# A change to a kernel

A Trainium2 kernel in raw Bass. Each change is traced through the code before it is run; then its result is given, and at the end why.

## The inputs

From the reference program:

~~~python
D_MODEL = 1024
BATCH = 1
SEQ = 256
DEPTH = 1
HG_HEADS = 8
HG_KEY_DIM = 128
HG_VAL_DIM = D_MODEL // HG_HEADS
HG_KEY = HG_HEADS * HG_KEY_DIM
HG_VAL = HG_HEADS * HG_VAL_DIM
HG_CHUNK = 64
SG_GROUPS = 8
SG_GROUP_DIM = 64
SG_WIDTH = SG_GROUPS * SG_GROUP_DIM
SG_CHUNK = 128
FFN_HIDDEN = ((8 * D_MODEL // 3 + 255) // 256) * 256
PLE_DIM = 256
EPS = 1e-6
IN_SPLITS = (HG_KEY, HG_KEY, HG_KEY, HG_VAL, HG_VAL, SG_WIDTH, SG_WIDTH, D_MODEL, D_MODEL)
N_IN = HG_KEY * 3 + HG_VAL * 2 + SG_WIDTH * 2 + D_MODEL * 2
HEAD_DIM_A = 64
N_HEADS_A = 8
WIDTH_A = N_HEADS_A * HEAD_DIM_A
DILATED_BRANCHES = ((128, 1), (512, 4), (2048, 16))
N_HEADS_B = 8
QK_NOPE_DIM = 64
QK_ROPE_DIM = 32
V_HEAD_DIM = 64
QK_HEAD_DIM_B = QK_NOPE_DIM + QK_ROPE_DIM
Q_LORA_RANK = 768
KV_LORA_RANK = 256
WIDTH_B = N_HEADS_B * V_HEAD_DIM
ROPE_THETA = 10000.0
MIX_WIDTH = WIDTH_A + WIDTH_B
D_FF = 4 * D_MODEL
REL_BUCKETS = 32
REL_MAX_DIST = 2048
Q_BLOCK = 128
IN_WIDTH = sum(IN_SPLITS_2)
def setup_inputs(seed=0):
    out = dict(first_inputs(seed))
    for name, value in second_inputs(seed + 1).items():
        if name != "x":
            out[name + "_2"] = value
    return out
def setup_inputs(seed=0):
    import zlib
    import numpy as np
    out = dict(_drawn_inputs(seed))
    spreads = {}
    factors = {'sg_ln_b': 5.306,
     'norm_mix_g_2': 5.322,
     'qnorm_a_g_2': 8.0,
     'knorm_a_g_2': 8.0,
     'cq_norm_g_2': 8.0,
     'ckv_norm_g_2': 8.0,
     'qnorm_b_g_2': 8.0,
     'knorm_b_g_2': 8.0,
     'norm_ffn_g_2': 5.669}
    for name, (base, spread) in spreads.items():
        noise = np.random.default_rng([zlib.crc32(name.encode()), seed]).standard_normal(out[name].shape)
        drawn = base * np.exp(spread * noise) if base else spread * noise
        out[name] = __import__('jax').numpy.asarray(drawn.astype(out[name].dtype))
    for name, factor in factors.items():
        out[name] = (out[name] * factor).astype(out[name].dtype)
    return out
~~~

## The kernel

This version passes the check below. Parts that the changes do not touch are left out, as marked.

~~~python
from contextlib import ExitStack
import numpy as np
import concourse.bass as bass
from concourse import mybir
F32 = mybir.dt.float32
F32R = mybir.dt.float32r
I32 = mybir.dt.int32
ALU = mybir.AluOpType
ACT = mybir.ActivationFunctionType
AX = mybir.AxisListType.X
P = 128
T = 256
# ... lines 13 to 15 left out
RING = 3
# ... lines 17 to 51 left out
for _name, _n in (("mix_pre", 8), ("gamma", 16), ("hg_norm", 8), ("mix_post", 8), ("ffn_pre", 8),
# ... lines 53 to 84 left out
def fill_counts():
    before, count = [], [0] * RING
    for u in range(UNITS):
        before.append(tuple(count))
        for b in banks_of(u):
            count[b] += 1
    return before
FILLS = fill_counts()
SIGNALS = {
    "sq": dict(n1=4, n2=4, n3=4, n4=4, n5=4, n6=4),
    "st": dict(n1=1, n3=1, n5=1, c=1, n6=1),
    "rx": dict(n1=1, n3=1, n5=1, c=1, n6=1),
# ... lines 97 to 104 stand in the diff
TOKEN = dict(mo=(2, 0, 1, 7), ff=(3, 4, 5, 6), out=(3, 4, 5, 6))
STAGE = dict(mo="n2", ff="n4")
SQUARED = dict(mo=(1, 3, 2, 4), ff=(1, 2, 3, 4))
TILES = {"o": 0, "mo": 2, "ff": 4}
TURNS = {"a": 0, "m": 4, "mo": 8, "ff": 12}
TURNED = dict(mo=(1, 2, 0, 7), ff=(3, 7, 0, 4))
def wide_units():
    units = []
    for j in WIDE1:
        units += [(U_F1 + 3 * j - 1, GATE_BANKS), (U_F1 + 3 * j, UP_BANKS)]
# ... lines 115 to 161 left out
def before(kind, stage):
    stages = list(SIGNALS[kind])
    return sum(SIGNALS[kind][s] for s in stages[:stages.index(stage)])
# ... lines 165 to 176 left out
def build_blocks(nc, w, xT, pT, par, cst, lvl, sgw, sgb, lnr, rel, oneh, maskb, pos, out):
    scratch = nc.dram_tensor("bias_scratch", [HEADS, 512], F32, kind="Internal").ap()
    ctx = ExitStack()
    with ctx:
# ... lines 181 to 183 left out
        def sem(name):
            if name not in sems:
                sems[name] = ctx.enter_context(nc.semaphore(name))
            return sems[name]
        whi = sb("whi", [P, SLOTS, UNIT], F32R)
        with nc.sbuf_tensor("raw", [P, SLOTS, UNIT], F32) as raw:
# ... lines 190 to 192 left out
        xh, xl = xx[:, :, 0, :], xx[:, :, 1, :]
# ... lines 194 to 233 left out
        def col(name, k=0, a=0, b=P):
            return par_s[a:b, PAR[name] + k:PAR[name] + k + 1]
# ... lines 236 to 257 left out
        bout = view(84, 4)
        G = []
        for g in range(2):
            a = 28 * g
            G.append(dict(q=view(a, 4), Q=(view(a + 4, 4), view(a + 8, 4)),
# ... lines 263 to 278 left out
        pT_s = view(80, 2)
# ... lines 280 to 305 left out
        probsT = work[:, 40 * T:46 * T].rearrange("p (n t) -> p n t", t=384)
        cosk, sink, turns = (view(80 + i, 1) for i in range(3))
        krw = work[:, 83 * T:84 * T].rearrange("p (k c) -> p k c", c=32)
        kraw, krt_a, krt_b = (work[:, 85 * T + 64 * i:85 * T + 64 * i + 64].rearrange("p (s c) -> p s c", s=2) for i in range(3))
        ang, red = view(86, 1), view(87, 1)
        maskb_s = view(46, 1)
        oneh_s = view(86, 2, 512)
        bvec = view(80, 2, 512)
        rel_s = view(82, 1)
        block = ctx.enter_context(nc.Block())
# ... lines 316 to 323 stand in the diff
                    sp.dma_start(raw[:, u, cols], w[stored(u)][:, cols]).then_inc(sem(PIECE_SIGNALS[i]), 16)
            for u in range(3, UNITS):
                if u >= SLOTS:
                    sp.wait_ge(sem("unit_used"), u + 1 - SLOTS)
                if by_rows(u):
                    first, half = row_pair(u)
                    for i in range(2):
                        dst = raw[:, u % SLOTS, 1024 * i:1024 * i + 1024].rearrange("p (n c) -> p n c", n=2)
                        src = w[stored(first + i)].rearrange("p (n c) -> p n c", n=2)[:, :, columns(half)]
                        sp.dma_start(dst, src).then_inc(sem(f"raw_in{u % SLOTS}"), 16)
                elif U_UQ <= u < U_WO:
                    rows = part_of(raw, u).rearrange("p (k h c) -> p k h c", h=4, c=96)
                    for h, k, n, v, at in query_runs(u - U_UQ):
                        _, i = query_place(h // 4, k)
                        src = w[stored(U_UQ + v)].rearrange("p (k c) -> p k c", c=P)[:, at:at + n, 0:96]
                        sp.dma_start(rows[:, i:i + n, h % 4, :], src).then_inc(sem(f"raw_in{u % SLOTS}"), 16)
                else:
                    sp.dma_start(raw[:, u % SLOTS, :], w[stored(u)]).then_inc(sem(f"raw_in{u % SLOTS}"), 16)
            for i, (s, m, n, _) in enumerate(OUT_PARTS):
                sp.wait_ge(sem("out_ready"), i + 1)
                ts = slice(s * P, (s + 1) * P)
                sp.dma_start(out[:, m:m + n, ts], x[:, m:m + n, ts]).then_inc(sem("out_sent"), 16)
            sp.wait_ge(sem("out_sent"), 16 * len(OUT_PARTS))
        @block.gpsimd
        def _(pool):
# ... lines 349 to 384 left out
                    keys_update(g, lv)
                    if g == 0 and 3 <= lv <= 6:
                        keep_in_range((lv - 3) // 2, (lv - 3) % 2)
            for g in range(2):
                pool.wait_ge(sem("tile_eps"), TILES["o"] + g + 1)
                nc.gpsimd.tensor_tensor(rs[:, 16 + 8 * g:24 + 8 * g], rs[:, 8 * g:8 * g + 8], half_s[:, 0:1].broadcast_to([P, 8]), ALU.pow)\
                    .then_inc(sem("tile_fac"), 1)
            pool.dma_start(pT_s, pT).then_inc(sem("p_in"), 16)
            def tile_factors(name):
                for t in range(2):
                    pool.wait_ge(sem("tile_eps"), TILES[name] + t + 1)
                    nc.gpsimd.tensor_tensor(fffac[:, t:t + 1], ffvar[:, t:t + 1], half_s[:, 0:1], ALU.pow).then_inc(sem("tile_fac"), 1)
            pool.wait_ge(sem("p_lo"), 1)
            pool.dma_start(oneh_s[0:33, 0, :], oneh).then_inc(sem("rel_in"), 16)
            pool.wait_ge(sem("rel_one"), 1)
            pool.dma_start(rel_s[0:32, 0, 0:HEADS], rel).then_inc(sem("rel_in"), 16)
            tile_factors("mo")
            token_factors(1)
            tile_factors("ff")
            pool.wait_ge(sem("bvec"), 1)
            pool.dma_start(scratch, bvec[0:HEADS, 0, :]).then_inc(sem("scr_out"), 16)
            pool.wait_ge(sem("scr_out"), 16)
            pool.dma_start(bias[:, :, :], bass.AP(scratch.tensor, 0, [[1, P], [512, HEADS], [1, T]])).then_inc(sem("scr_out"), 16)
            pool.dma_start(ang[64:96, 0, :].bitcast(I32), pos[0:1, :].broadcast_to([32, T])).then_inc(sem("p_in"), 16)
            token_factors(2)
# ... lines 410 to 446 left out
        def _(act):
            A = nc.scalar.activation
            def split_hi(u):
                slot = u % SLOTS
                act.wait_ge(sem(f"raw_in{slot}"), raw_count(u))
                hi, full = (part_of(v, u) for v in (whi, raw))
                if u == U_PLE:
                    A(ple_hi, late_blocks(raw), ACT.Copy)
                A(hi, full, ACT.Copy).then_inc(sem("hi_ready"), 1)
# ... lines 456 to 464 left out
            def gained_hi(name, gain, dst, k):
                for t in (2 * k, 2 * k + 1):
                    ins = A(xh[:, dst + t, :], x[:, t, :], ACT.Copy, scale=col(gain, t))
                ins.then_inc(sem("act_hi"), 1)
# ... lines 469 to 473 left out
            def bc_copy(name):
                act.wait_ge(sem("norm_bc"), before("bc", name) + 1)
                A(bcs[:, :], ps[7][:, T:2 * T], ACT.Copy).then_inc(sem("norm_bcs"), 1)
            act.dma_start(par_s[:, :], par).then_inc(sem("par_in"), 16)
            act.wait_ge(sem("warm_set"), 2)
            A(warm[:, :], wtile[:, 0:1], ACT.Copy)
            act.wait_ge(sem("par_in"), 16)
            def first_hi(i):
                u, cols = first_piece(i)
                act.wait_ge(sem(PIECE_SIGNALS[i]), 32 if reused(i) else 16)
                A(whi[:, u, cols], raw[:, u, cols], ACT.Copy).then_inc(sem(split_signal("hi", i)[0]), 1)
            def first_squares(k):
# ... lines 486 to 493 stand in the diff
            split_hi(3)
            act.wait_ge(sem("gam_sub"), 1)
            A(lb[:, 1, :], lb[:, 0, :], ACT.Exp).then_inc(sem("gam_exp"), 1)
            act.wait_ge(sem("half"), 1)
            A(warm[:, :], half_s[:, 0:1], ACT.Gelu)
            act.wait_ge(sem("rtok"), 1)
            for s in range(2):
                evac(U_ZV + s, zv[:, s, :], ACT.Gelu, scale=rtok[:, 0, s:s + 1])
            split_hi(4)
            bc_copy("n1")
# ... lines 504 to 531 left out
            def gate_bounds(u):
# ... lines 533 to 537 left out
                A(K_, K_, ACT.Sigmoid, scale=-1.0).then_inc(sem("z_k"), 1)
                act.wait_ge(sem("lb"), 1)
                act.wait_ge(sem("z_k"), k_index(u) + 1)
                for h in (2 * m, 2 * m + 1):
                    c = 8 * (part - 1) + 4 * g + h
                    A(H["F"][part - 1][:, h, :], H["F"][part - 1][:, h, :], ACT.Identity, scale=lb[:, 2, c:c + 1],
                      bias=lb[:, 0, c:c + 1])
                    ins = A(H["K"][part - 1][:, h, :], H["K"][part - 1][:, h, :], ACT.Copy, scale=lb[:, 2, c:c + 1])
                ins.then_inc(sem("gates"), 1)
            def heads_hi_turned(j):
                act.wait_ge(sem("tile_turned"), TURNS["a"] + j + 1)
                for h in (2 * j, 2 * j + 1):
                    ins = A(xh[:, 8 + h, :], ps[3 + j][:, (h % 2) * T:(h % 2 + 1) * T], ACT.Copy, scale=col("hg_norm", h))
                ins.then_inc(sem("act_hi"), 1)
            for u in range(4, 32):
# ... lines 553 to 563 left out
                if u >= U_GA and u % 2 == 1:
# ... lines 565 to 567 left out
                    for s in range(2):
                        evac(u - 1 + s, dst[:, s, columns(m // 2)], func, scale=rtok[:, 0, s:s + 1])
# ... lines 570 to 590 left out
                        if g == 0:
                            gate_bounds(u)
                elif u < U_GA:
                    if (u - U_ZI) % 2 == 1:
                        filled(u)
                        half = (u - U_ZI) // 2
                        for s in range(2):
                            evac(u - 1 + s, zi[:, s, half * 512:half * 512 + 512], ACT.Copy, scale=rtok[:, 0, s:s + 1])
                    ahead(u)
                for step in behind.get(u, ()):
                    hgrn_act(*step)
                if u == 7:
                    act.wait_ge(sem("b_out"), 1)
                    A(xh[:, 16:20, :], bout, ACT.Copy).then_inc(sem("b_hi"), 1)
            heads_hi_turned(2)
            heads_hi_turned(3)
            def merged_hi(j):
                act.wait_ge(sem("tile_turned"), TURNS["m"] + j + 1)
                A(xh[:, 2 * j:2 * j + 2, :], two(ps[MERGED_BANKS[j]][:, :]), ACT.Copy).then_inc(sem("act_hi"), 1)
            for n in range(2):
                ahead(U_WB + n)
            ahead(U_WA)
            ahead(U_WA + 1)
            merged_hi(0)
            merged_hi(1)
            ahead(U_WA + 2)
            merged_hi(2)
            merged_hi(3)
            ahead(U_WA + 3)
            def tile_square(name, b):
                A(ysq[:, b, :], ps[TOKEN[name][b]][:, :], ACT.Square, accum_out=ffsum[:, b:b + 1]).then_inc(sem("norm_sq"), 1)
            def tile_scaled(name, b):
                act.wait_ge(sem("tile_fac"), TILES[name] + b // 2 + 1)
                A(ytok[:, b // 2, (b % 2) * 512:(b % 2 + 1) * 512], ps[TOKEN[name][b]][:, :], ACT.Copy,
                  scale=fffac[:, b // 2:b // 2 + 1]).then_inc(sem(name + "_act_scaled"), 1)
            act.wait_ge(sem("p_in"), 16)
            A(xh[:, 16:18, :], pT_s, ACT.Copy).then_inc(sem("p_hi"), 1)
            ahead(U_WOUT)
            filled(U_WOUT + 1)
            tile_square("mo", 0)
            tile_square("mo", 2)
            ahead(U_WOUT + 1)
            act.wait_ge(sem("mo_bank"), 1)
            tile_square("mo", 1)
            ahead(U_WOUT + 2)
            filled(U_WOUT + 3)
            tile_square("mo", 3)
            tile_scaled("mo", 2)
            tile_scaled("mo", 3)
            for k in range(4):
                act.wait_ge(sem("mo_x"), 2 * k + 2)
                gained_hi("n3", "ffn_pre", 8, k)
# ... lines 643 to 665 left out
            bc_copy("n3")
# ... lines 667 to 686 left out
            for b in range(4):
# ... lines 688 to 691 left out
                tile_square("ff", b)
            tile_scaled("ff", 1)
            tile_scaled("ff", 3)
            act.wait_ge(sem("ff_bank"), 4)
            A(plx[:, PLE_EARLY:8, :], two(ps[2][:, :]), ACT.Copy).then_inc(sem("ple_copy"), 1)
            for k in range(4):
                act.wait_ge(sem("ff_x"), 2 * k + 2)
                A(xh[:, 2 * k:2 * k + 2, :], x[:, 2 * k:2 * k + 2, :], ACT.Copy).then_inc(sem("act_hi"), 1)
            ahead(U_PG - 1)
            for m in range(4):
# ... lines 702 to 707 left out
                gained_hi("n5", "mix2", 8, m)
# ... lines 709 to 715 left out
            def keys_evac_tok():
                filled(U_KA + 1)
                for t in range(2):
                    A(ka_sq[:, t, :], ps[(U_KA + t) % RING][:, :], ACT.Square, scale=rtok[:, 2, t:t + 1]).then_inc(sem("sa_sq"), 1)
                for t in range(2):
                    evac(U_KA + t, ka_tok[:, t, :], ACT.Copy, scale=rtok[:, 2, t:t + 1])
            def queries_evac_tok():
                filled(U_QA + 1)
                for t in range(2):
                    evac(U_QA + t, qa_tok[:, t, :], ACT.Copy, scale=rtok[:, 2, t:t + 1])
# ... lines 726 to 728 left out
            def rope_keys():
                act.wait_ge(sem("rope_key"), 2)
                for t in range(2):
                    src = ps[5][:, 32 * t:32 * t + 32]
                    A(krt_sq[:, t, :], src, ACT.Square, scale=rtok[:, 2, t:t + 1], accum_out=rs[:, 16 + t:17 + t])
                    ins = A(kraw[:, t, :], src, ACT.Copy, scale=rtok[:, 2, t:t + 1])
                ins.then_inc(sem("krt"), 1)
            def heads_keys(j):
                act.wait_ge(sem("sa_turned"), 1 + j)
                A(ka[:, 2 * j:2 * j + 2, :], two(ps[3 + j][:, :]), ACT.Copy, scale=gqk[:, 0:1]).then_inc(sem("ka_n"), 1)
            def latents_hi(i):
                k = LATENTS[i]
                act.wait_ge(sem("act_y"), before("y", "c") + i + 1)
                A(xh[:, 2 * k:2 * k + 2, :], yc[:, 2 * k:2 * k + 2, :], ACT.Copy).then_inc(sem("act_hi"), 1)
            ahead(U_CQ)
            ahead(U_CQ + 1)
            bc_copy("n5")
# ... lines 746 to 749 left out
            act.wait_ge(sem("norm_bc"), before("bc", "c") + 1)
# ... lines 751 to 775 left out
            def softmax_exp(p, ahead_of_last=None):
# ... lines 777 to 780 left out
                for hh in range(2):
                    for s in range(2):
# ... lines 783 to 786 left out
                        A(probs[:, 2 * (p % 2) + hh, sl], probs[:, 2 * (p % 2) + hh, sl], ACT.Exp,
                          scale=-1.0, bias=smx[:, p % 2, 1, k:k + 1], accum_out=smx[:, p % 2, 2, k:k + 1]).then_inc(sem("head_exp"), 1)
            def normalise_second(p):
                act.wait_ge(sem("head_rec"), p + 1)
                L = probs[:, 2 * (p % 2) + 1, :]
                A(L[:, 0:P], L[:, 0:P], ACT.Copy, scale=smx[:, p % 2, 0, 2:3]).then_inc(sem("head_p"), 1)
                A(L[:, P:384], L[:, P:384], ACT.Copy, scale=smx[:, p % 2, 0, 3:4]).then_inc(sem("head_p"), 1)
# ... lines 794 to 813 left out
            def keys_evac(j):
                act.wait_ge(sem("kt_mm"), j + 1)
                A(kb[0:96, 2 * j:2 * j + 2, :], two(ps[4 - j % 2][0:96, :]), ACT.Copy, scale=gkb[0:96, :]).then_inc(sem("kb_n"), 1)
# ... lines 817 to 825 left out
            def queries_turned(j):
                act.wait_ge(sem("qt_mm"), j + 1)
                A(qb[0:96, 2 * j:2 * j + 2, :], two(ps[TURN_BANKS[j]][0:96, :]), ACT.Copy, scale=gqb[0:96, :]).then_inc(sem("q_n"), 1)
            filled(U_VA + 1)
            for s in range(2):
                evac(U_VA + s, va[:, s, :], ACT.Copy, scale=rtok[:, 2, s:s + 1])
# ... lines 832 to 876 left out
            for m in range(4):
                act.wait_ge(sem("wo_x"), 4 + m + 1)
                gained_hi("n6", "ffn2", 0, m)
# ... lines 880 to 897 left out
            for i, (s, m, n, _) in enumerate(OUT_PARTS):
# ... lines 899 to 904 left out
                A(otok[:, s, m * P:(m + n) * P], ps[TOKEN["out"][b]][:, at:at + n * P], ACT.Copy, scale=r2[:, s:s + 1])\
                    .then_inc(sem("out_scaled"), 1)
        @block.vector
        def _(dve):
# ... lines 909 to 916 left out
            def split_lo(u):
                dve.wait_ge(sem("hi_ready"), u + 1)
                lo, full, hi = (part_of(v, u) for v in (wlo, raw, whi))
                if u == U_PLE:
                    V.tensor_tensor(ple_lo, late_blocks(raw), ple_hi.bitcast(F32), ALU.subtract)
                V.tensor_tensor(lo, full, hi.bitcast(F32), ALU.subtract)\
# ... lines 923 to 929 left out
            def norm_factors(name, n, w=2):
                dve.wait_ge(sem("norm_stats"), before("st", name) + 1)
# ... lines 932 to 934 left out
            def fold(sq):
                for n in (4, 2, 1):
                    ins = V.tensor_tensor(sq[:, 0:n, :], sq[:, 0:n, :], sq[:, n:2 * n, :], ALU.add)
                    if n > 1:
                        link(ins)
                ins.then_inc(sem("folded"), 1)
            def fold_pair(sq, k):
                if k:
                    link(V.tensor_tensor(sq[:, 0:2, :], sq[:, 0:2, :], sq[:, 2 * k:2 * k + 2, :], ALU.add))
# ... lines 944 to 950 stand in the diff
                ins.then_inc(sem("act_lo"), 1)
            def factors_by_tile(n):
                return bcs[:, :].unsqueeze(1).broadcast_to([P, n, T])
            def scaled(u, dst):
                dve.wait_ge(sem("unit_used"), u + 1)
                V.tensor_tensor(dst, two(ps[u % RING][:, :]), factors_by_tile(2), ALU.mult).then_inc(sem(f"evac{u % RING}"), 1)
            def activated(u):
                dve.wait_ge(sem("z_act"), z_index(u) + 1)
            V.memset(wtile, 1.0).then_inc(sem("warm_set"), 1)
            V.memset(mean_s[:, :], 1.0 / D).then_inc(sem("warm_set"), 1)
            dve.wait_ge(sem("par_in"), 16)
            def first_lo(i):
                u, cols = first_piece(i)
                name, n = split_signal("hi", i)
                dve.wait_ge(sem(name), n)
                V.tensor_tensor(wlo[:, u, cols], raw[:, u, cols], whi[:, u, cols].bitcast(F32), ALU.subtract)\
                    .then_inc(sem(split_signal("lo", i)[0]), 1)
# ... lines 968 to 977 stand in the diff
                    if i == 7:
                        first_sum(2)
                        first_sum(3)
                        V.tensor_tensor(sq1[:, 0, :], sq1[:, 0, :], sq1[:, 1, :], ALU.add).then_inc(sem("folded"), 1)
            gam = par_s[:, PAR["gamma"]:PAR["gamma"] + 16]
            V.tensor_tensor(lb[:, 0, :], gam, gam, ALU.subtract).then_inc(sem("gam_sub"), 1)
            norm_factors("n1", 0)
            split_lo(3)
            dve.wait_ge(sem("gam_exp"), 1)
            link(V.reciprocal(lb[:, 0, :], lb[:, 1, :]))
            link(V.tensor_tensor(lb[:, 1, :], lb[:, 1, :], lb[:, 0, :], ALU.mult))
            link(V.tensor_tensor(lb[:, 0, :], lb[:, 1, :], lb[:, 1, :], ALU.subtract))
# ... lines 990 to 1002 left out
            for s in range(2):
                link(V.scalar_tensor_tensor(zv[:, s, :], zv[:, s, :], mv[:, s, 0:1], lnr_s[:, 0, :], ALU.subtract, ALU.mult))
# ... lines 1005 to 1063 left out
            def heads_lo_turned(j):
                dve.wait_ge(sem("act_hi"), before("hi", "a") + j + 1)
                for h in (2 * j, 2 * j + 1):
                    ins = V.scalar_tensor_tensor(xl[:, 8 + h, :], ps[3 + j][:, (h % 2) * T:(h % 2 + 1) * T], col("hg_norm", h),
                                                 xh[:, 8 + h, :].bitcast(F32), ALU.mult, ALU.subtract)
                ins.then_inc(sem("act_lo"), 1)
            for u in range(2, 32):
# ... lines 1071 to 1109 left out
                if u == 5:
                    for b in range(2):
                        dve.wait_ge(sem("sg_mm"), b + 1)
                        s2 = sgb_s[:, 2 * b:2 * b + 2, :].unsqueeze(2).broadcast_to([P, 2, 2, P])
                        o4 = bout[:, 2 * b:2 * b + 2, :].rearrange("p j (s t) -> p j s t", s=2)
                        link(V.tensor_tensor(o4, ps[3 + b][:, :].rearrange("p (j s t) -> p j s t", j=2, s=2), s2, ALU.add))
                    activated(U_ZU + 1)
                    V.tensor_tensor(bout, bout, zu, ALU.mult).then_inc(sem("b_out"), 1)
                if 4 <= u < U_ZI:
                    g, r = divmod(u - 4, 6)
                    part, m = divmod(r, 2)
                    if g == 0 and part and r < 5:
                        gates(g, part - 1, m)
                if u == 7:
                    dve.wait_ge(sem("b_hi"), 1)
                    V.tensor_tensor(xl[:, 16:20, :], bout, xh[:, 16:20, :].bitcast(F32), ALU.subtract).then_inc(sem("b_lo"), 1)
            def merged_lo(j):
                dve.wait_ge(sem("act_hi"), before("hi", "m") + j + 1)
                V.tensor_tensor(xl[:, 2 * j:2 * j + 2, :], two(ps[MERGED_BANKS[j]][:, :]),
                                xh[:, 2 * j:2 * j + 2, :].bitcast(F32), ALU.subtract).then_inc(sem("act_lo"), 1)
            def b_gated(n):
                for s in range(2):
                    if s == 0:
                        dve.wait_ge(sem("mixer_half"), n + 1)
                    else:
                        dve.wait_ge(sem("unit_used"), U_WB + n + 1)
                    evacuated(U_GB + 2 * n + s)
                    V.tensor_tensor(mtmp[:, s, columns(n)], gb[:, s, columns(n)], ps[B_BANKS[n][s]][:, :], ALU.mult)\
                        .then_inc(sem("gated_b"), 1)
# ... lines 1139 to 1166 left out
                dve.wait_ge(sem("tile_fac"), TILES[name] + b // 2 + 1)
                V.tensor_scalar(ytok[:, b // 2, (b % 2) * 512:(b % 2 + 1) * 512], ps[TOKEN[name][b]][:, :],
                                fffac[:, b // 2:b // 2 + 1], None, ALU.mult).then_inc(sem(name + "_scaled"), 1)
            def tile_mean(name, t):
                dve.wait_ge(sem("norm_sq"), before("sq", STAGE[name]) + SQUARED[name][2 * t + 1])
                link(V.tensor_tensor(ffvar[:, t:t + 1], ffsum[:, 2 * t:2 * t + 1], ffsum[:, 2 * t + 1:2 * t + 2], ALU.add))
                V.tensor_scalar(ffvar[:, t:t + 1], ffvar[:, t:t + 1], 1.0 / D, EPS, ALU.mult, ALU.add).then_inc(sem("tile_eps"), 1)
            def tile_residual(name, gain, m):
                if m % 2 == 0:
                    dve.wait_ge(sem("tile_turned"), TURNS[name] + m // 2 + 1)
                V.scalar_tensor_tensor(x[:, m, :], ps[TURNED[name][m // 2]][:, (m % 2) * T:(m % 2 + 1) * T], col(gain, m),
                                       x[:, m, :], ALU.mult, ALU.add).then_inc(sem(name + "_x"), 1)
            dve.wait_ge(sem("p_hi"), 1)
            V.tensor_tensor(xl[:, 16:18, :], pT_s, xh[:, 16:18, :].bitcast(F32), ALU.subtract).then_inc(sem("p_lo"), 1)
            V.memset(rel_s[0:33, 0, 0:HEADS], 1.0).then_inc(sem("rel_one"), 1)
            ahead(U_WOUT)
            ahead(U_WOUT + 1)
            tile_mean("mo", 0)
            tile_scaled("mo", 0)
            tile_scaled("mo", 1)
            tile_mean("mo", 1)
            dve.wait_ge(sem("tile_fac"), TILES["mo"] + 2)
            ahead(U_WOUT + 2)
            for k in range(4):
                tile_residual("mo", "mix_post", 2 * k)
                tile_residual("mo", "mix_post", 2 * k + 1)
                if k:
                    gained_lo("n3", "ffn_pre", 8, k - 1)
            gained_lo("n3", "ffn_pre", 8, 3)
            ahead(U_WOUT + 3)
            for k in range(4):
                dve.wait_ge(sem("norm_sq"), before("sq", "n3") + k + 1)
# ... lines 1199 to 1235 left out
            def hidden_lo(j, slot_h, hidden_name, base):
                dve.wait_ge(sem(hidden_name + "_hi"), j + 1)
                V.tensor_tensor(xl[:, base + 2 * slot_h:base + 2 * slot_h + 2, :], hid[slot_h],
                                xh[:, base + 2 * slot_h:base + 2 * slot_h + 2, :].bitcast(F32), ALU.subtract)\
                    .then_inc(sem(hidden_name + "_lo"), 1)
            norm_factors("n3", 1)
            split_lo(U_F1 + RING)
            dve.wait_ge(sem("norm_bcs"), before("bcs", "n3") + 1)
# ... lines 1244 to 1268 left out
            def x_lo(k):
                dve.wait_ge(sem("act_hi"), before("hi", "ff") + k + 1)
                V.tensor_tensor(xl[:, 2 * k:2 * k + 2, :], x[:, 2 * k:2 * k + 2, :], xh[:, 2 * k:2 * k + 2, :].bitcast(F32),
                                ALU.subtract).then_inc(sem("act_lo"), 1)
            tile_mean("ff", 0)
            tile_scaled("ff", 0)
            tile_mean("ff", 1)
            tile_scaled("ff", 2)
            for k in range(4):
                tile_residual("ff", "ffn_post", 2 * k)
                tile_residual("ff", "ffn_post", 2 * k + 1)
# ... lines 1280 to 1287 left out
            for m in range(4):
                u = U_PG + m
                if m:
                    gained_lo("n5", "mix2", 8, m - 1)
# ... lines 1292 to 1300 left out
            gained_lo("n5", "mix2", 8, 3)
            for k in range(4):
                dve.wait_ge(sem("norm_sq"), before("sq", "n5") + k + 1)
# ... lines 1304 to 1306 left out
            norm_factors("n5", 2)
# ... lines 1308 to 1313 left out
            def logits_row(p):
# ... lines 1315 to 1319 left out
                for hh in range(2):
# ... lines 1321 to 1324 left out
                    for s, (r, sl) in enumerate(((r0, slice(0, P)), (r1, slice(P, 384)))):
                        if p < 4:
                            ins = V.scalar_tensor_tensor(L[:, sl], ps[3 + hh][:, sl], rh[:, r:r + 1], tab[s], ALU.mult, ALU.subtract)
# ... lines 1328 to 1345 left out
            def heads_lo(p):
                dve.wait_ge(sem("head_mh"), p + 1)
                V.tensor_tensor(xl[:, 8 + p, :], ps[HEADS_BANK[p]][:, 0:T], xh[:, 8 + p, :].bitcast(F32), ALU.subtract)\
# ... lines 1349 to 1353 left out
            dve.wait_ge(sem("norm_bcs"), before("bcs", "n5") + 1)
# ... lines 1355 to 1386 left out
            def latents(i):
                k = LATENTS[i]
                for t in (2 * k, 2 * k + 1):
                    gain = col("cq", t) if t < 6 else col("ckv", t - 6)
# ... lines 1391 to 1395 left out
            def latents_lo(i):
                k = LATENTS[i]
                dve.wait_ge(sem("act_hi"), before("hi", "c") + i + 1)
                V.tensor_tensor(xl[:, 2 * k:2 * k + 2, :], yc[:, 2 * k:2 * k + 2, :], xh[:, 2 * k:2 * k + 2, :].bitcast(F32),
                                ALU.subtract).then_inc(sem("act_lo"), 1)
            link(V.scalar_tensor_tensor(gqk[:, :], col("qa"), -1.0, col("ka"), ALU.mult, ALU.mult))
            link(V.memset(gkb[:, :], -1.0))
            link(V.memset(gqb[:, :], 1.0))
            link(V.tensor_copy(gqb[0:64, :], col("qb", 0, 0, 64)))
            link(V.tensor_scalar(gkb[0:64, :], col("kb", 0, 0, 64), -1.0, None, ALU.mult))
            dve.wait_ge(sem("norm_bcs"), before("bcs", "c") + 1)
# ... lines 1407 to 1424 left out
            link(V.tensor_scalar(c_, c_, 12582912.0, None, ALU.subtract))
# ... lines 1426 to 1433 left out
            def rotary():
                dve.wait_ge(sem("sin"), 2)
                sgn = cst_s[64:96, C_SIGN:C_SIGN + 1]
                link(V.tensor_scalar(turns[64:96, 0, :], cosk[64:96, 0, :], col("qb", 0, 64, 96), None, ALU.mult))
                link(V.tensor_scalar(turns[0:32, 0, :], cosk[64:96, 0, :], col("kb", 0, 64, 96), None, ALU.mult))
                link(V.tensor_scalar(turns[96:128, 0, :], sink[64:96, 0, :], col("qb_swap", 0, 64, 96), sgn, ALU.mult, ALU.mult))
                V.tensor_scalar(turns[32:64, 0, :], sink[64:96, 0, :], col("kb_swap", 0, 64, 96), sgn, ALU.mult, ALU.mult).then_inc(sem("rope"), 1)
# ... lines 1441 to 1535 left out
            gained_lo("n6", "ffn2", 0, 0)
            dve.wait_ge(sem("wo_bank"), 2)
            add_wo(2, 1)
            gained_lo("n6", "ffn2", 0, 1)
            dve.wait_ge(sem("unit_used"), U_WO + 4)
            add_wo(3, 3)
            gained_lo("n6", "ffn2", 0, 2)
            gained_lo("n6", "ffn2", 0, 3)
# ... lines 1544 to 1559 left out
            dve.wait_ge(sem("norm_sq"), before("sq", "n6") + 4)
            fold(sq3)
            for j in range(1, PAIRS2):
                u0 = U_F2 + 2 * j - 1
                square_wide(j, u0, j % 3)
                if j == 1:
                    dve.wait_ge(sem("norm_stats"), before("st", "n6") + 1)
# ... lines 1567 to 1579 left out
        def _(pe):
            mm = nc.tensor.matmul
            def mm3(out, slot, at, tile, start, stop, width=P, skip=False):
                hi = whi[:, slot, at:at + width]
                mm(out, hi, xh[:, tile, :], start=start, stop=False, skip_group_check=skip)
                mm(out, hi, xl[:, tile, :], start=False, stop=False, skip_group_check=skip)
# ... lines 1586 to 1593 left out
            def first_unit(u, base, x_name, b=None):
# ... lines 1595 to 1599 left out
                for pair in range(4):
                    blocks = [(m, k) for k in (2 * pair, 2 * pair + 1) for m in range(2)]
                    pe.wait_ge(sem("act_hi"), before("hi", x_name) + pair + 1)
# ... lines 1603 to 1606 left out
                    pe.wait_ge(sem("act_lo"), before("lo", x_name) + pair + 1)
                    for m, k in blocks:
                        w = slice((8 * m + k) * P, (8 * m + k + 1) * P)
                        last = mm(o[m], whi[:, u % SLOTS, w], xl[:, base + k, :], start=False, stop=k == 7, skip_group_check=True)
                used(last)
            def two_tiles(u, base, x_name=None, between=None, beside=None):
                arrived(u)
                bank_free(u, u % RING)
                for m in range(2):
                    if between and m:
                        between()
                    for k in range(8):
                        if x_name and m == 0 and k % 4 == 0:
                            pe.wait_ge(sem("act_lo"), before("lo", x_name) + k // 4 + 1)
# ... lines 1621 to 1624 left out
            def token_major(u0, base, x_name=None, between=None, inside=None, beside=None, rows=False, half=None):
                for n in range(2):
                    u = u0 + n
                    arrived(u)
                    for s in range(2):
# ... lines 1630 to 1634 left out
                        for k in range(4):
                            t = base + 4 * n + k
                            if x_name and s == 0 and k % 2 == 0:
                                pe.wait_ge(sem("act_lo"), before("lo", x_name) + 2 * n + k // 2 + 1)
# ... lines 1639 to 1645 left out
                            mm(o, xl[:, t, xs], wh, start=False, stop=False)
# ... lines 1647 to 1667 left out
                for s in range(2):
                    last = token_sums(ps[7], s, sq[:, 0, :], s * P, mean_s[:, 0:1], start=True, stop=True)
                last.then_inc(sem("norm_stats"), 1)
            def norm_bc(name):
                pe.wait_ge(sem("norm_factors"), before("rx", name) + 1)
                for s in range(2):
                    last = nc.tensor.transpose(ps[7][:, T + s * P:T + (s + 1) * P], rx[:, s, :], ident)
                last.then_inc(sem("norm_bc"), 1)
            def first_products(i):
# ... lines 1677 to 1688 stand in the diff
                pe.wait_ge(sem(name), n)
                for s in range(2):
                    last = mm(o[s], xh[:, i, xs[s]], wlo[:, u, cols], start=False, stop=i == 7)
                return last
            def first_parts(u, base, inside=None):
                bank_free(u, u % RING)
                pe.wait_ge(sem("first_hi" if u == U_ZU else "hi_ready"), split_signal("hi", 8)[1] if u == U_ZU else u + 1)
                w = lambda m, k: slice((8 * m + k) * P, (8 * m + k + 1) * P)
                o = [ps[u % RING][:, m * T:(m + 1) * T] for m in range(2)]
                blocks = [(m, k) for m in range(2) for k in range(8)]
                for m, k in blocks:
# ... lines 1700 to 1702 left out
                    mm(o[m], whi[:, u % SLOTS, w(m, k)], xl[:, base + k, :], start=False, stop=False, skip_group_check=True)
# ... lines 1704 to 1781 left out
            def heads_turned(g):
                pe.wait_ge(sem("act_y"), before("y", "a") + g + 1)
# ... lines 1784 to 1789 left out
            def first_norm():
                norm_stats("n1", sq1)
            def first_bc():
                pe.wait_ge(sem("cst_in"), 16)
                norm_bc("n1")
            for u in range(U_ZU, U_WB):
# ... lines 1796 to 1811 left out
                        continue
                else:
                    steps = [lambda step=step: hgrn_pe(*step) for step in inside.get(u, ())]
                    if u in (U_ZU, U_ZU + 1):
                        first_parts(u, 0, first_norm if u == U_ZU else first_bc)
                        continue
                    two_tiles(u, 0, between=lambda: [step() for step in steps])
                if u == U_Q[0]:
                    spatial_mix(0)
                    spatial_mix(1)
                for step in behind.get(u, ()):
                    hgrn_pe(*step)
            heads_turned(1)
            pe.wait_ge(sem("b_lo"), 1)
            bank_free(U_WB, B_BANKS[0][0])
            for n in range(2):
                u = U_WB + n
                arrived(u)
                if n:
                    pe.wait_ge(sem("act_lo"), before("lo", "a") + 2)
                for s in range(2):
                    xs = slice(s * P, (s + 1) * P)
                    o = ps[B_BANKS[n][s]][:, :]
                    for k in range(4):
                        wh, wl = (by_rows_part(v, u % SLOTS, k) for v in (whi, wlo))
                        mm(o, xh[:, 16 + k, xs], wh, start=k == 0, stop=False)
                        mm(o, xl[:, 16 + k, xs], wh, start=False, stop=False)
# ... lines 1839 to 1842 left out
            def merged_turned(n):
                pe.wait_ge(sem("act_y"), before("y", "m") + 2 * n + 2)
# ... lines 1845 to 1852 left out
            def token_down(name, slot, base, b, kk, first, end):
# ... lines 1854 to 1858 left out
                mm(o, xl[:, base + kk, xs], whi[:, slot, wc], start=False, stop=False, skip_group_check=True)
# ... lines 1860 to 1863 left out
            def mixed(s, c, k):
# ... lines 1865 to 1869 left out
                mm(o, xl[:, k, xs], wh, start=False, stop=False, skip_group_check=True)
# ... lines 1871 to 1873 left out
            for n in range(2):
                for s in range(2):
                    if n == 0:
                        bank_free(U_WOUT, TOKEN["mo"][2 * s])
                    for k in range(4 * n, 4 * n + 4):
                        if s == 0 and k % 2 == 0:
                            pe.wait_ge(sem("act_lo"), before("lo", "m") + k // 2 + 1)
# ... lines 1881 to 1896 left out
                        last = mm3(ps[3 + m // 2][:, (m % 2) * T:(m % 2 + 1) * T], U_PLE % SLOTS, (2 * m + k) * P, 16 + k, k == 0, k == 1)
                return last
            def ple_late():
                for m in range(PLE_EARLY, 8):
                    o = ps[2][:, (m % 2) * T:(m % 2 + 1) * T]
                    for k in range(2):
                        at = slice((2 * (m - PLE_EARLY) + k) * P, (2 * (m - PLE_EARLY) + k + 1) * P)
                        wh, wl = (v.rearrange("p n t -> p (n t)")[:, at] for v in (ple_hi, ple_lo))
                        mm(o, wh, xh[:, 16 + k, :], start=k == 0, stop=False)
                        mm(o, wh, xl[:, 16 + k, :], start=False, stop=False)
                        last = mm(o, wl, xh[:, 16 + k, :], start=False, stop=k == 1)
                return last
            arrived(U_PLE)
            pe.wait_ge(sem("p_lo"), 1)
            ple_part(range(3))
            pe.wait_ge(sem("mo_scaled"), 2)
            for m in range(2, 6):
                turned("mo", 0, m)
            ple_part(range(3, 4))
            pe.wait_ge(sem("mo_act_scaled"), 1)
            for m in range(4):
                if m < 2:
                    turned("mo", 0, m)
                last = turned("mo", 1, m)
                if m % 2:
                    last.then_inc(sem("tile_turned"), 1)
# ... lines 1923 to 1957 left out
            first_unit(U_F1, 8, "n3")
            first_parts(U_F1 + 1, 8)
            norm_stats("n3", sq3)
            def ffn1_step(j, u):
# ... lines 1962 to 1967 left out
                else:
                    used(pair_tiles(u, 8, between=lambda: norm_bc("n3")))
# ... lines 1970 to 1979 left out
                for kk in range(2):
                    for b in range(4):
                        last = token_down("ff", (u + 2) % SLOTS, 2 * ((j - 1) % 2), b, kk, first and kk == 0, False)
# ... lines 1983 to 1987 left out
            for b in range(4):
                for kk in range(2):
                    last = token_down("ff", (U_PG - 1) % SLOTS, 2 * ((PAIRS1 - 1) % 2), b, kk, False, kk == 1)
# ... lines 1991 to 1995 left out
            for m in range(2):
                turned("ff", 0, m)
            ple_late().then_inc(sem("ff_bank"), 1)
            pe.wait_ge(sem("ff_act_scaled"), 1)
            for m in range(2, 8):
                turned("ff", 0, m)
            for h in range(2):
                pe.wait_ge(sem(("ff_scaled", "ff_act_scaled")[h]), 2)
                for m in range(4 * h, 4 * h + 4):
                    last = turned("ff", 1, m)
# ... lines 2006 to 2010 left out
            for m in range(4):
                if m == 0:
                    first_unit(U_PG, 0, "ff")
# ... lines 2014 to 2017 left out
            def latent_stats():
                pe.wait_ge(sem("c_folded"), 2)
                pe.wait_ge(sem("norm_bcs"), before("bcs", "n5") + 1)
# ... lines 2021 to 2024 left out
            def latent_bc():
                pe.wait_ge(sem("norm_factors"), before("rx", "c") + 1)
# ... lines 2027 to 2043 left out
            first_unit(U_CQ, 8, "n5")
            two_tiles(U_CQ + 1, 8, between=lambda: norm_stats("n5", sq3))
            two_tiles(U_CQ + 2, 8, between=lambda: norm_bc("n5"))
# ... lines 2047 to 2062 left out
            pe.wait_ge(sem("act_lo"), before("lo", "c") + 1)
            for s in range(2):
# ... lines 2065 to 2067 left out
                for k in range(2):
# ... lines 2069 to 2071 left out
                    mm(ps[b][:, :], xl[:, 6 + k, xs], whi[:, u % SLOTS, wc], start=False, stop=False)
# ... lines 2073 to 2147 left out
            for t in range(2):
                b = 1 + t
                pe.wait_ge(sem(f"evac{b}"), FILLS[U_UK][b])
                for k in range(2):
# ... lines 2152 to 2154 left out
                    mm(ps[b][:, :], xl[:, 6 + k, xs], wh, start=False, stop=False)
# ... lines 2156 to 2160 left out
            def queries(i):
                g, part = divmod(i, 3)
                for k in (2 * part, 2 * part + 1):
# ... lines 2164 to 2167 left out
                    if (g, k) == (0, 0):
                        pe.wait_ge(sem("act_lo"), before("lo", "c") + 4)
                        pe.wait_ge(sem("evac0"), FILLS[U_UK][0])
                    for t in range(2):
# ... lines 2172 to 2179 left out
                        mm(o, xl[:, k, xs], whi[:, u % SLOTS, wc], start=False, stop=False)
# ... lines 2181 to 2270 left out
            first_unit(U_F2, 0, "n6", 5)
            def stats_read():
                pe.wait_ge(sem("eps_added"), list(NORMS).index("n6") + 1)
# ... lines 2274 to 2290 left out
            for j in range(1, PAIRS2):
                ffn2_step(j, U_F2 + 2 * j - 1)
                if j == 1:
                    norm_stats("n6", sq3)
# ... lines 2295 to 2319 left out
def _weights(a):
    f = lambda n: np.asarray(a[n], np.float32) if a[n].ndim == 2 else np.asarray(a[n][0], np.float32)
    w = f("w_in")
    q, ff, fb, zi, zg, zu, zv, ga, gb = np.split(w, np.cumsum([1024] * 5 + [512] * 2 + [1024]), axis=1)
    parts = [_wide(zv), _channel_blocks(zu)]
    for g in range(2):
        parts += [_channel_blocks(m[:, 512 * g:512 * g + 512]) for m in (q, ff, fb)]
# ... lines 2327 to 2390 left out
def kernel(**a):
# ... lines 2392 to 2396 left out
    arrays = {
        "w": _weights(a),
        "xT": f("x")[0].T.reshape(DT, P, T).transpose(1, 0, 2),
# ... lines 2400 to 2414 left out
~~~

## The check

Each version is built for the chip and then run in the instruction-level simulator with its race detector on. The run must end, and the outputs must be finite and agree with the reference within bounds. A version can fail by a data race, a semaphore race, a deadlock, NaN or inf, wrong values, a read of memory that it has not written, or a refusal by the build. The simulator fills memory that was never written with NaN and refuses most reads of bytes that still belong to an earlier tile.

## Change 1, to the kernel above

~~~diff
--- before.py
+++ after.py
@@ -97,8 +97,8 @@
     "bc": dict(n1=1, n3=1, n5=1, c=1, n6=1),
     "bcs": dict(n1=1, n3=1, n5=1, c=1, n6=1),
     "y": dict(a=2, m=4, c=4),
-    "hi": dict(n1=4, a=4, m=4, n3=4, ff=4, n5=4, c=4, n6=4),
-    "lo": dict(n1=4, a=4, m=4, n3=4, ff=4, n5=4, c=4, n6=4),
+    "hi": dict(n1=5, a=4, m=4, n3=4, ff=4, n5=4, c=4, n6=4),
+    "lo": dict(n1=5, a=4, m=4, n3=4, ff=4, n5=4, c=4, n6=4),
 }
 FOLDED = ("n1", "n3", "n5", "n6")
 NORMS = ("n1", "n3", "n5", "c", "n6")
@@ -316,8 +316,11 @@
         @block.sync
         def _(sp):
             for k, pieces in enumerate(PIECES):
-                sp.dma_start(x[:, 2 * k:2 * k + 2, :], xT[:, 2 * k:2 * k + 2, :]).then_inc(sem(f"x_in{k}"), 16)
+                if k:
+                    sp.dma_start(x[:, 2 * k:2 * k + 2, :], xT[:, 2 * k:2 * k + 2, :]).then_inc(sem(f"x_in{k}"), 16)
                 for i in pieces:
+                    if k == 0:
+                        sp.dma_start(x[:, i, :], xT[:, i, :]).then_inc(sem("x_in0"), 16)
                     u, cols = first_piece(i)
                     if reused(i):
                         sp.wait_ge(sem(PIECE_SIGNALS[i]), 16)
@@ -486,8 +489,12 @@
                 A(sq1[:, 2 * k:2 * k + 2, :], x[:, 2 * k:2 * k + 2, :], ACT.Square).then_inc(sem("norm_sq"), 1)
             for k, pieces in enumerate(PIECES):
                 act.wait_ge(sem(f"x_in{k}"), 16)
-                gained_hi("n1", "mix_pre", 0, k)
+                if k:
+                    gained_hi("n1", "mix_pre", 0, k)
                 for i in pieces:
+                    if k == 0:
+                        act.wait_ge(sem("x_in0"), 16 * i + 16)
+                        A(xh[:, i, :], x[:, i, :], ACT.Copy, scale=col("mix_pre", i)).then_inc(sem("act_hi"), 1)
                     first_hi(i)
                     if i in (2, 3, 6, 7):
                         first_squares((2, 3, 6, 7).index(i))
@@ -944,7 +951,7 @@
                 if k == 3:
                     V.tensor_tensor(sq[:, 0, :], sq[:, 0, :], sq[:, 1, :], ALU.add).then_inc(sem("folded"), 1)
             def gained_lo(name, gain, dst, k):
-                dve.wait_ge(sem("act_hi"), before("hi", name) + k + 1)
+                dve.wait_ge(sem("act_hi"), before("hi", name) + k + (2 if name == "n1" else 1))
                 for t in (2 * k, 2 * k + 1):
                     ins = V.scalar_tensor_tensor(xl[:, dst + t, :], x[:, t, :], col(gain, t), xh[:, dst + t, :].bitcast(F32),
                                                  ALU.mult, ALU.subtract)
@@ -968,10 +975,17 @@
             def first_sum(k):
                 dve.wait_ge(sem("norm_sq"), k + 1)
                 link(V.tensor_tensor(sq1[:, 0:2, :], sq1[:, 0:2, :], sq1[:, 2 * k:2 * k + 2, :], ALU.add))
+            def first_x_lo(i):
+                dve.wait_ge(sem("act_hi"), i + 1)
+                V.scalar_tensor_tensor(xl[:, i, :], x[:, i, :], col("mix_pre", i), xh[:, i, :].bitcast(F32), ALU.mult, ALU.subtract)\
+                    .then_inc(sem("act_lo"), 1)
             for k, pieces in enumerate(PIECES):
-                dve.wait_ge(sem(f"x_in{k}"), 16)
-                gained_lo("n1", "mix_pre", 0, k)
+                dve.wait_ge(sem(f"x_in{k}"), 16 if k else 32)
+                if k:
+                    gained_lo("n1", "mix_pre", 0, k)
                 for i in pieces:
+                    if k == 0:
+                        first_x_lo(i)
                     first_lo(i)
                     if i == 6:
                         first_sum(1)
@@ -1677,12 +1691,13 @@
                 u, cols = first_piece(i)
                 o = [ps[(U_ZV + s) % RING][:, :] for s in range(2)]
                 xs = [slice(s * P, (s + 1) * P) for s in range(2)]
-                pe.wait_ge(sem("act_hi"), i // 2 + 1)
+                arrivals = i // 2 + 2 if i else 1
+                pe.wait_ge(sem("act_hi"), arrivals)
                 name, n = split_signal("hi", i)
                 pe.wait_ge(sem(name), n)
                 for s in range(2):
                     mm(o[s], xh[:, i, xs[s]], whi[:, u, cols], start=i == 0, stop=False)
-                pe.wait_ge(sem("act_lo"), i // 2 + 1)
+                pe.wait_ge(sem("act_lo"), arrivals)
                 for s in range(2):
                     mm(o[s], xl[:, i, xs[s]], whi[:, u, cols], start=False, stop=False)
                 name, n = split_signal("lo", i)
~~~

### Trace

1. The hunks, in order.
 - `SIGNALS`: the "hi" and "lo" counts of n1 go from 4 to 5, so every `before("hi", ...)` and `before("lo", ...)` for a later stage grows by 1.
 - SP: for k = 0 the load of `x[:, 0:2, :]` becomes one load of `x[:, i, :]` per piece, each adding 16 to `x_in0`.
 - ACT: for k = 0, one Copy per tile into `xh[:, i, :]`, after a wait for `x_in0` at `16 * i + 16`; each adds 1 to `act_hi`.
 - DVE `gained_lo`: the n1 threshold on `act_hi` is k + 2.
 - DVE: new `first_x_lo(i)` writes `xl[:, i, :]` and adds 1 to `act_lo`; the k = 0 wait on `x_in0` is 32.
 - PE `first_products`: waits on `act_hi` and `act_lo` use `arrivals`.

2. Counts on `act_hi`. `PIECES` is left out; the name `x[:, i, :]` and the old `i // 2 + 1` wait fit k = 0 holding pieces 0 and 1, then 2 and 3, and so on. ACT adds 1 at i = 0 (value 1), 1 at i = 1 (value 2), then `gained_hi("n1", "mix_pre", 0, k)` adds 1 at k = 1, 2, 3 (values 3, 4, 5). The total is 5, equal to `n1=5`. Stage a then starts at 5, as `before("hi", "a")` now says. This closes.

3. Counts on `act_lo`. `first_x_lo(0)` gives 1, `first_x_lo(1)` gives 2, and `gained_lo` at k = 1, 2, 3 gives 3, 4, 5. That is 5 again. Waits such as `before("lo", "a") + 2` shift with the table. Closed.

4. Do the DVE thresholds match their producers? `first_x_lo(i)` waits for `act_hi` at i + 1: 1 for tile 0 and 2 for tile 1, and both are the Copy that writes that tile of `xh`. `gained_lo` for n1 at k = 1 waits for 3, the increment of `gained_hi` on tiles 2 and 3; at k = 3 it waits for 5, tiles 6 and 7. For any other name the term stays k + 1. Closed.

5. Do the PE thresholds match? i = 0: `arrivals` is 1. i = 1: 0 + 2 = 2. i = 2 and 3: 3. i = 4 and 5: 4. i = 7: 3 + 2 = 5. Each is the increment after the write of the tile read by `mm(o[s], xh[:, i, xs[s]], ...)` or by the `xl` product. Closed.

6. Can the new order block? At k = 0 DVE waits for `x_in0` at 32, which needs only the two loads of SP. Before the second x load, SP issues the weight piece of i = 0, with a wait on `PIECE_SIGNALS[i]` only if `reused(0)`; the first piece has no earlier user of its signal. That wait, where it occurs, counts DMA increments issued earlier by SP itself. ACT at i = 0 needs `x_in0` and the weight piece, nothing from DVE. PE needs ACT and DVE. No cycle appears.

7. Operands. The Copy reads fp32 `x[:, i, :]` in SBUF with a per-partition scale and writes `xh[:, i, :]`, the same form that `gained_hi` uses per tile. `scalar_tensor_tensor` has the same operands as the loop body of `gained_lo`. The load has 128 partitions and 256 contiguous fp32 per partition. All are legal, and no space is added.

8. Later reads of tiles 0 and 1 of x. `first_squares(0)` runs at i = 2 and reads `x[:, 0:2, :]`; by then ACT has passed its wait for 32. DVE reads x only after its own wait for 32. With both loads counted in full, 32 can be met only by both being complete. These reads are safe.

9. The ACT read at i = 0. The wait in force is `act.wait_ge(sem(f"x_in{k}"), 16)` and then `act.wait_ge(sem("x_in0"), 16 * i + 16)`, which is 16 again. Then `A(xh[:, 0, :], x[:, 0, :], ...)` reads the first tile. Does 16 mean that the load of tile 0 has landed? The increments on `x_in0` are 16 from the load of tile 0 and 16 from the load of tile 1. SP issues load 0, the weight piece of i = 0, then load 1. No line between makes SP wait for `x_in0`, and the load of tile 1 also precedes the `reused(1)` wait in the loop body. So both are in flight together.

10. Could queue order give the guarantee? The Trainium skill's page "DMA: Bandwidth & Descriptors" says that completion is not FIFO per issuing engine, and that with two DMAs in flight on one semaphore a wait for the first 16 can be met by a mix of early engine completions from both. With 128 partitions each load runs on 16 SDMA engines; twelve increments from load 0 and four from load 1 would reach 16 while four engines of load 0 still owe tile 0. The weight DMA between them orders nothing either, since the same page orders no DMA across engines.

11. Does another wait cover tile 0 before the read? ACT has earlier waited for `par_in` and `warm_set`, which concern other data. The wait for the weight piece in `first_hi(0)` comes after the Copy and concerns `raw`. Nothing else stands between. The threshold 16 is thus a wait that different increments can meet, and the read of `x[:, 0, :]` behind it has no order with load 0.

12. How do the unchanged lines treat a shared signal? For a reused piece SP does `sp.wait_ge(sem(PIECE_SIGNALS[i]), 16)` before issuing the second DMA on that signal, so 16 and 32 each have one meaning. For `raw_in{slot}` the two row loads of a `by_rows` unit share a signal, and the printed ACT wait is on the one count `raw_count(u)`, whose body is left out. The new `x_in0` follows the first pattern's thresholds without its wait. The suspicion is not closed by any printed line.

13. Weighing. Counts, thresholds, operands and progress all hold, and values would be right if the loads completed in order. The fault is the intermediate wait for 16 on `x_in0` with two unordered DMA increments outstanding. It is structural, present on every schedule, and met at the start of the kernel. It shows first as a semaphore race on `x_in0`; the unordered read of `x[:, 0, :]` on ACT is its consequence, so a data race report is the second possibility. The forecast is a semaphore race.

Verdict before the run: it fails with a semaphore race (chance of passing: 7 in 100).

### Result

The version failed with a semaphore race.

~~~text
SemaphoreRace: Activation (I-534) waits for semaphore $100 x_in0 >= 16, which can be met by SP (I-52) (incremented it to 16) and also by SP (I-54) (incremented it to 32): on hardware the wait may pass after either.
~~~

## Trying a fix

Steps 9 to 11 found this fault. I-534 is the Activation wait for `x_in0` at 16; I-52 and I-54 are SP's loads of tiles 0 and 1, both in flight. Tile 1 needs a separate semaphore; `out_sent`, idle until the output loads are stored, costs none.

~~~diff
--- before.py
+++ after.py
@@ -321,5 +321,5 @@
                 for i in pieces:
                     if k == 0:
-                        sp.dma_start(x[:, i, :], xT[:, i, :]).then_inc(sem("x_in0"), 16)
+                        sp.dma_start(x[:, i, :], xT[:, i, :]).then_inc(sem(("x_in0", "out_sent")[i]), 16)
                     u, cols = first_piece(i)
                     if reused(i):
@@ -347,5 +347,5 @@
                 ts = slice(s * P, (s + 1) * P)
                 sp.dma_start(out[:, m:m + n, ts], x[:, m:m + n, ts]).then_inc(sem("out_sent"), 16)
-            sp.wait_ge(sem("out_sent"), 16 * len(OUT_PARTS))
+            sp.wait_ge(sem("out_sent"), 16 * len(OUT_PARTS) + 16)
         @block.gpsimd
         def _(pool):
@@ -494,5 +494,5 @@
                 for i in pieces:
                     if k == 0:
-                        act.wait_ge(sem("x_in0"), 16 * i + 16)
+                        act.wait_ge(sem(("x_in0", "out_sent")[i]), 16)
                         A(xh[:, i, :], x[:, i, :], ACT.Copy, scale=col("mix_pre", i)).then_inc(sem("act_hi"), 1)
                     first_hi(i)
@@ -981,5 +981,7 @@
                     .then_inc(sem("act_lo"), 1)
             for k, pieces in enumerate(PIECES):
-                dve.wait_ge(sem(f"x_in{k}"), 16 if k else 32)
+                dve.wait_ge(sem(f"x_in{k}"), 16)
+                if k == 0:
+                    dve.wait_ge(sem("out_sent"), 16)
                 if k:
                     gained_lo("n1", "mix_pre", 0, k)
~~~

Each wait for 16 now has one possible source: `x_in0` counts only tile 0, and `out_sent` counts only tile 1 until the stores, which follow `out_ready` and so likely both early waits. The final wait grows by the same 16. No semaphore is added, which matters because the core has only 256, of which some are reserved. The risks are a left-out use of `out_sent` and a left-out fixed count on `act_hi` or `act_lo`; both seem unlikely. Chance of passing: 88 in 100.

The patched version passed the check.

The run passed, which bears out the cause; the patched version was not run on a chip. The patch cures the fault: both loads stay in flight and each early wait counts one of them. It gives up no part of the change, but `out_sent` now serves two uses. That nothing else uses it, that the stores come after both early waits, and that `PIECES` starts with (0, 1), are guesses at left-out lines. Tile 1 did not strictly need a separate semaphore: an SP wait for `x_in0` at 16 before the second load would also remove the race. The late increments on `out_sent` come from the output stores, not from loads.

## Why change 1 failed

The deciding rule is in the Trainium skill, "DMA: Bandwidth & Descriptors": engine completions of a second DMA in flight can fill the count of the first. By that page the fault is real on a chip: ACT could read part of tile 0 before it lands. No chip run is shown. Before the change, one load raised `x_in0` to 16, so 16 was the full count.

The trace in hindsight. The forecast was right, and by the real cause. Steps 9 and 10 decided it, and step 11 found no other wait that covers the read.

The recount gives 5 for `act_hi` and 5 for `act_lo`, and `arrivals` of 1, 2, 3, 3, 4, 4, 5, 5.

Step 2 inferred the contents of `PIECES`, which is left out. Step 6 guessed that the first piece has no earlier user of its signal. The patch changes no increment or threshold on `act_hi` or `act_lo`, and the patched version passes. That supports steps 2 to 6 but does not prove each of them.

To carry over. When one DMA is split into several on the same semaphore, check every wait below the new total. Such a wait is safe if each increment that it does not count is ordered after the wait, or after the increments that it counts, as when the issuer waits out the earlier DMA before it issues the next. A semaphore per load, or a wait for the full total, also removes the race.
